# A change to a kernel

A Trainium2 kernel in Tile. Each change is traced through the code before it is run; then its result is given, and at the end why.

## The inputs

From the reference program:

~~~python
D_MODEL = 1024
BATCH = 1
SEQ = 512
DEPTH = 2
N_MIXERS = 2
N_HEADS = 16
HEAD_DIM = D_MODEL // N_HEADS
Q_BLOCK = 128
SSM_GROUP = 16
N_GROUPS = D_MODEL // SSM_GROUP
STATE = 64
D_FF = ((8 * D_MODEL // 3 + 127) // 128) * 128
CONV_W = 3
N_ATTN = (DEPTH + 1) // 2
N_SSM = DEPTH // 2
EPS = 1e-6
DT_MIN = 1e-3
DT_MAX = 1e-1
kernel_name = "hybrid_stickbreak_s5_convffn_adaln"
_drawn_inputs = setup_inputs
def setup_inputs(seed: int = 0) -> dict:
    key = jax.random.key(seed)
    ks = iter(jax.random.split(key, 40))
    nrm = lambda shape, std: jax.random.normal(next(ks), shape, jnp.float32) * std
    D, G, P, H, F = D_MODEL, N_GROUPS, STATE, SSM_GROUP, D_FF
    n_idx = jnp.arange(P, dtype=jnp.float32)
    inp = {}
    inp["x"] = nrm((BATCH, SEQ, D), 1.0)
    inp["c"] = nrm((BATCH, D), 1.0)
    inp["norm_mix"] = 1.0 + nrm((DEPTH, D), 0.02)
    inp["norm_ffn"] = 1.0 + nrm((DEPTH, D), 0.02)
    inp["w_mod"] = nrm((DEPTH, D, 6 * D), 0.5 * D ** -0.5)
    inp["b_mod"] = nrm((DEPTH, 6 * D), 0.02)
    inp["w_qkv"] = nrm((N_ATTN, D, 3 * D), D ** -0.5)
    inp["w_o_attn"] = nrm((N_ATTN, D, D), D ** -0.5)
    inp["w_in_ssm"] = nrm((N_SSM, D, D), D ** -0.5)
    inp["a_re"] = -0.5 + nrm((N_SSM, G, P), 0.01)
    inp["a_im"] = math.pi * n_idx + nrm((N_SSM, G, P), 0.01)
    inp["log_dt"] = jax.random.uniform(next(ks), (N_SSM, G), jnp.float32,
                                       math.log(DT_MIN), math.log(DT_MAX))
    inp["b_re"] = nrm((N_SSM, G, P, H), (2 * H) ** -0.5)
    inp["b_im"] = nrm((N_SSM, G, P, H), (2 * H) ** -0.5)
    inp["c_re"] = nrm((N_SSM, G, H, P), (2 * P) ** -0.5 * 4.0)
    inp["c_im"] = nrm((N_SSM, G, H, P), (2 * P) ** -0.5 * 4.0)
    inp["d_skip"] = nrm((N_SSM, D), 1.0)
    inp["w_glu"] = nrm((N_SSM, D, D), D ** -0.5)
    inp["b_glu"] = nrm((N_SSM, D), 0.02)
    inp["w_o_ssm"] = nrm((N_SSM, D, D), D ** -0.5)
    inp["w_up"] = nrm((DEPTH, D, 2 * F), D ** -0.5)
    inp["conv_w"] = nrm((DEPTH, CONV_W, 2 * F), CONV_W ** -0.5)
    inp["conv_b"] = nrm((DEPTH, 2 * F), 0.02)
    inp["w_down"] = nrm((DEPTH, F, D), F ** -0.5)
    inp["norm_out"] = 1.0 + nrm((D,), 0.02)
    inp["w_fin"] = nrm((D, 2 * D), 0.5 * D ** -0.5)
    inp["b_fin"] = nrm((2 * D,), 0.02)
    return inp
def setup_inputs(seed=0):
    import zlib
    import numpy as np
    out = dict(_drawn_inputs(seed))
    spreads = {}
    factors = {'norm_mix': 8.0,
     'norm_ffn': 7.087,
     'a_re': 64.0,
     'b_im': 2.688,
     'c_im': 2.677,
     'b_glu': 64.0,
     'conv_b': 7.45,
     'norm_out': 8.333,
     'b_re': 2.978,
     'c_re': 2.949,
     'b_fin': 2.902}
    for name, (base, spread) in spreads.items():
        noise = np.random.default_rng([zlib.crc32(name.encode()), seed]).standard_normal(out[name].shape)
        drawn = base * np.exp(spread * noise) if base else spread * noise
        out[name] = __import__('jax').numpy.asarray(drawn.astype(out[name].dtype))
    for name, factor in factors.items():
        out[name] = (out[name] * factor).astype(out[name].dtype)
    return out
~~~

## The kernel

This version passes the check below. Parts that the changes do not touch are left out, as marked.

~~~python
import math
from contextlib import ExitStack, contextmanager
import concourse.bass as bass
import concourse.tile as tile
from concourse import mybir
F32 = mybir.dt.float32
F32R = mybir.dt.float32r
BF16 = mybir.dt.bfloat16
I32 = mybir.dt.int32
AF = mybir.ActivationFunctionType
ALU = mybir.AluOpType
PSUM = bass.MemoryType.PSUM
DRAM = bass.MemoryType.DRAM
P = 128
T = 512
D = 1024
KD = D // P
F = 2816
NF = F // P
NH = 16
HD = 64
NG = 64
NPAIR = NG // 2
CH = 8
NC = T // CH
EPS = 1e-6
NEG = -1.0e30
NW = 5
MIDK = 3
HEADK = 2
UV = 2
NGLU = 4
NU = 4
MIDN = 4
TAIL = 3
_COLS = [("c0", KD), ("norm_mix", 2 * KD), ("norm_ffn", 2 * KD), ("b_mod", 96), ("norm_out", KD),
         ("b_fin", 16), ("b_glu", KD), ("conv_w", 2 * 3 * 2 * NF), ("conv_b", 2 * 2 * NF),
         ("d_skip", KD), ("log_dt", NPAIR), ("a_re", NPAIR), ("a_im", NPAIR)]
_OFF = {}
_n = 0
for _k, _w in _COLS:
    _OFF[_k] = _n
    _n += _w
NSMALL = _n
def trunk(tc, I, out, tap=lambda *a: None):
    with ExitStack() as ctx:
        _trunk(ctx, tc, I, out, tap)
def _trunk(ctx, tc, I, out, tap):
    nc = tc.nc
    V, S, G, PE, SP = nc.vector, nc.scalar, nc.gpsimd, nc.tensor, nc.sync
    def pool(name, bufs=1, **kw):
        return ctx.enter_context(tc.tile_pool(name=name, bufs=bufs, **kw))
# ... lines 53 to 57 left out
    mm = pool("mm", 6, space=PSUM)
    aux = pool("aux", 2, space=PSUM)
    dram = pool("dram", space=DRAM)
    def bank(p=None, name="ps"):
        p = p or mm
        return p.tile([P, 512], F32, tag="b", name=name)
    x = [xp.tile([P, T], F32, tag=f"x{k}", name=f"x{k}") for k in range(KD)]
    small = cp.tile([P, NSMALL], F32, tag="small", name="small")
    consts = cp.tile([P, 272], F32, tag="consts", name="consts")
    gctx = ExitStack()
    gvp = gctx.enter_context(tc.tile_pool(name="gemv", bufs=1, side="right"))
    cact = gvp.tile([P, D], F32, tag="cact", name="cact")
    junk = gvp.tile([P, D], BF16, tag="junk", name="junk")
    crow = wp.tile([P, D], F32, tag="wraw", bufs=3, name="crow")[0:1, :]
# ... lines 72 to 75 left out
    SP.dma_start(small, I["small"])
    ident = consts[:, 0:128]
    maskf = consts[:, 128:256]
    delta = consts[:, 256:272]
    ones = cp.tile([P, P], F32, tag="ones", name="ones")
    V.memset(ones, 1.0)
    epst = cp.tile([P, 1], F32, tag="epst", name="epst")
    V.memset(epst, EPS)
    identb = cp.tile([P, P], BF16, tag="identb", name="identb")
    maskb = cp.tile([P, P], BF16, tag="maskb", name="maskb")
    V.tensor_copy(identb, ident)
    V.tensor_copy(maskb, maskf)
    def sm(name, i=0, n=KD):
        o = _OFF[name] + i
        return small[:, o:o + n]
    def load_w(src, n=D, l_eng=None, name="w"):
        raw = wp.tile([P, D], F32, tag="wraw", bufs=3, name=name + "_r")
        wh = wp.tile([P, D], F32R, tag="wH", bufs=NW, name=name + "_h")
        wl = wp.tile([P, D], F32R, tag="wL", bufs=NW, name=name + "_l")
        SP.dma_start(raw[:, :n], src)
        S.activation(wh[:, :n], raw[:, :n], AF.Copy)
        (l_eng or V).tensor_tensor(wl[:, :n], raw[:, :n], wh[:, :n].bitcast(F32), ALU.subtract)
        return wh, wl
    def mm3(ps, lhs, rhs, start, stop, pinned=False):
        (ah, al), (bh, bl) = lhs, rhs
        ins = PE.matmul(ps, ah, bh, start=start, stop=False)
        if pinned:
            tc.keep_in_program_order(ins)
        PE.matmul(ps, ah, bl, start=False, stop=False)
        PE.matmul(ps, al, bh, start=False, stop=stop)
    def wk(w, k):
        return w[0][:, k * P:(k + 1) * P], w[1][:, k * P:(k + 1) * P]
    raw = cp.tile([P, 112], F32, tag="modraw", name="modraw")
    mod = cp.tile([P, 112], F32, tag="mod", name="mod")
    G.memset(raw, 0.0)
    def gemv_step(col, pinned=True, w=None):
        if w is None:
            w = gvp.tile([P, D], F32, tag="wg", bufs=2, name=f"wg{col}")
        SP.dma_start(w, I["w_modT"][col * P:(col + 1) * P, :])
        ins = V.scalar_tensor_tensor(junk, w, 1.0, cact, ALU.mult, ALU.mult, accum_out=raw[:, col:col + 1])
        if pinned:
            tc.keep_in_program_order(ins)
    def gemv_fin(col, n=KD):
        b = sm("b_mod", col, n) if col < 96 else sm("b_fin", col - 96, n)
        V.tensor_tensor(mod[:, col:col + n], raw[:, col:col + n], b, ALU.add)
    def mcol(l, v, j):
        return l * 48 + v * 8 + j
    bgq = []
    for l, v in [(0, 2), (0, 3), (0, 4), (0, 5)] + [(1, v) for v in range(6)] + [(2, 0), (2, 1)]:
        for j in range(KD):
            bgq.append((mcol(l, v, j), None))
        bgq.append((None, mcol(l, v, 0)))
    def bg(n):
        while n > 0 and bgq:
            c, f = bgq.pop(0)
            if c is None:
                gemv_fin(f)
            else:
                gemv_step(c)
                n -= 1
        if bgq and bgq[0][0] is None:
            gemv_fin(bgq.pop(0)[1])
    def scale_of(name, l, base):
        a = cp.tile([P, KD], F32, tag=f"A{name}{l}", name=f"A{name}{l}")
        V.scalar_tensor_tensor(a, mod[:, base:base + KD], 1.0, sm(name, l * KD), ALU.add, ALU.mult)
        return a
    HALF = (slice(0, T // 2), slice(T // 2, T))
    FULL = slice(0, T)
    def new_acc():
        return np_.tile([P, T], F32, tag="acc", bufs=1, name="acc")
    def acc_sq(acc, k, cr=FULL):
        if k == 0:
            S.activation(acc[:, cr], x[0][:, cr], AF.Square)
        else:
            sq = np_.tile([P, T], F32, tag="sq", bufs=2, name="sq")
            S.activation(sq[:, cr], x[k][:, cr], AF.Square)
            V.tensor_tensor(acc[:, cr], acc[:, cr], sq[:, cr], ALU.add)
    def rstd_new(acc):
        return dict(acc=acc, ps=bank(aux, "stat"), dg=np_.tile([P, T], F32, tag="dg", bufs=1, name="dg"), bc={})
    def pe_pin(ins):
        tc.keep_in_program_order(ins)
    def sqrt_table(acc):
        warm = np_.tile([P, 1], F32, tag="warm", bufs=1, name="warm")
        tc.keep_in_program_order(S.activation(warm, acc[:, 0:1], AF.Sqrt, scale=1.0 / D))
    def rstd_stat(R, cr, pinned=False):
        t0, t1 = cr.start // P, cr.stop // P
        ps, dg = R["ps"], R["dg"]
        for i in range(t0, t1):
            ins = PE.matmul(ps[:, i:i + 1], R["acc"][:, i * P:(i + 1) * P], ones[:, 0:1], start=True, stop=True)
            if pinned:
                pe_pin(ins)
        v, sd, y, t = (np_.tile([P, 4], F32, tag=g, bufs=2, name=g)[:, :t1 - t0] for g in ("nv", "nsd", "ny", "ntm"))
        S.activation(sd, ps[:, t0:t1], AF.Sqrt, bias=epst, scale=1.0 / D)
        V.tensor_scalar(v, ps[:, t0:t1], 1.0 / D, EPS, ALU.mult, ALU.add)
        V.reciprocal(y, sd)
# ... lines 171 to 173 left out
        for i in range(t0, t1):
            V.tensor_scalar(dg[:, i * P:(i + 1) * P], ident, y[:, i - t0:i - t0 + 1], None, ALU.mult)
    def rstd_bc(R, cr, pl, pinned=False):
        bc = bank(pl, "rbc")
        ins = PE.matmul(bc[:, cr], ones, R["dg"][:, cr], start=True, stop=True)
        if pinned:
            pe_pin(ins)
        R["bc"][cr.start] = bc
    def new_h():
        hh = [hp_.tile([P, T], F32R, tag=f"hH{k}", name=f"hH{k}") for k in range(KD)]
        hl = [hp_.tile([P, T], F32R, tag=f"hL{k}", name=f"hL{k}") for k in range(KD)]
        return hh, hl
    pin = {}
    def half_cols(ap, cr):
        return ap.rearrange("p (j c) -> p j c", j=CH)[:, :, cr.start // CH:cr.stop // CH]
    def norm_tile(h, k, bc, a, b, cr=FULL, perm=False):
        n = cr.stop - cr.start
        t = np_.tile([P, T], F32, tag="nt1", bufs=2, name="nt1")[:, :n]
        u = np_.tile([P, T], F32, tag="nt2", bufs=1, name="nt2")[:, :n]
# ... lines 193 to 195 left out
        hf = hh.bitcast(F32)
        src = t
        if perm:
            hh, hl = half_cols(h[0][k], cr), half_cols(h[1][k], cr)
            hf = hh.bitcast(F32)
            u = u.rearrange("p (j c) -> p j c", j=CH)
            src = t.rearrange("p (c j) -> p j c", j=CH)
        act = S.activation(hh, src, AF.Identity, bias=b[:, k:k + 1], scale=a[:, k:k + 1])
        eng = V if k < UV and cr.start == 0 else G
        pin["pool"] = eng.tensor_scalar(u, src, a[:, k:k + 1], b[:, k:k + 1], ALU.mult, ALU.add)
        dve = V.tensor_tensor(hl, u, hf, ALU.subtract)
        if first:
            pin["head"] = [act, pin["pool"], dve]
    @contextmanager
    def behind_head():
        with ExitStack() as st:
            for ins in pin["head"]:
                st.enter_context(tc.issue_after(ins.ins))
            yield
    def resid(mt, ps, gate, cr, acc2, perm):
        xs, pv = x[mt][:, cr], ps[:, cr]
        if perm:
            xs = xs.rearrange("p (c j) -> p j c", j=CH)
            pv = half_cols(ps, cr)
        V.scalar_tensor_tensor(xs, pv, gate, xs, ALU.mult, ALU.add)
        if acc2 is not None:
            acc_sq(acc2, mt, cr)
    def out_proj(wsrc, rhs, gcol, acc2, nm, tail=TAIL, perm=False, n=D, after=lambda: None):
        nk = len(rhs)
        whole = KD - (tail if acc2 is not None else 0)
        def cols(ap, cr):
            return half_cols(ap, cr) if perm and cr != FULL else ap[:, cr]
        def run(ps, w, cr, mid=None):
            for k in range(nk):
                mk = MIDK if nk > 6 else MIDN
                if mid and k == mk:
                    mid()
                mm3(cols(ps, cr), wk(w, k), (cols(rhs[k][0], cr), cols(rhs[k][1], cr)), k == 0, k == nk - 1, bool(mid) and k == mk)
        def gate(mt):
            return mod[:, gcol + mt:gcol + mt + 1]
        for mt in range(whole):
            w = load_w(wsrc(mt), n=n, name=f"{nm}{mt}")
            ps = bank(name=f"{nm}{mt}")
            run(ps, w, FULL)
            resid(mt, ps, gate(mt), FULL, acc2, perm)
            after()
        ws = [(mt, load_w(wsrc(mt), n=n, name=f"{nm}{mt}"), bank(name=f"{nm}{mt}")) for mt in range(whole, KD)]
        if acc2 is None:
            return None
        sqrt_table(acc2)
        R = rstd_new(acc2)
        ca, cb = HALF
        for mt, w, ps in ws:
            run(ps, w, ca)
            resid(mt, ps, gate(mt), ca, acc2, perm)
        rstd_stat(R, ca)
        for mt, w, ps in ws:
            run(ps, w, cb, mid=(lambda: rstd_bc(R, ca, aux, True)) if mt == KD - 1 else None)
            resid(mt, ps, gate(mt), cb, acc2, perm)
        return R
    def ffn(l, R, prep=None):
        b = mod[:, mcol(l, 3, 0):mcol(l, 3, 0) + KD]
        a = scale_of("norm_ffn", l, mcol(l, 4, 0))
        h = new_h()
        acc2 = new_acc()
        with ExitStack() as fc:
            fp = fc.enter_context(tc.tile_pool(name=f"ffn{l}", bufs=1, reuse_waits="tile"))
            def up_w(i, s):
                r = (l * 2 * NF + 2 * i + s) * P
                return load_w(I["w_up"][r:r + P, :], name=f"up{l}_{i}_{s}", l_eng=G if i < 2 else V), bank(name=f"up{l}_{i}_{s}")
            def conv(i, s, ps):
                mt = s * NF + i
                ca = fp.tile([P, T], F32, tag=f"ca{s}", bufs=2, name=f"ca{s}")
                cw = _OFF["conv_w"] + l * 3 * 2 * NF + mt
                cb = _OFF["conv_b"] + l * 2 * NF + mt
                tapw = [small[:, cw + q * 2 * NF:cw + q * 2 * NF + 1] for q in range(3)]
                S.activation(ca, ps, AF.Identity, bias=small[:, cb:cb + 1], scale=tapw[2])
                V.scalar_tensor_tensor(ca[:, 1:], ps[:, :T - 1], tapw[1], ca[:, 1:], ALU.mult, ALU.add)
                V.scalar_tensor_tensor(ca[:, 2:], ps[:, :T - 2], tapw[0], ca[:, 2:], ALU.mult, ALU.add)
                return ca
            def glu(i, j, cg, cv):
                S.activation(cg, cg, AF.Silu)
                m = fp.tile([P, T], F32, tag="gm", bufs=1, name="gm")
                V.tensor_tensor(m, cg, cv, ALU.mult)
                gh = fp.tile([P, T], F32R, tag=f"gH{j}", name=f"gH{i}")
                gl = fp.tile([P, T], F32R, tag=f"gL{j}", name=f"gL{i}")
                S.activation(gh, m, AF.Copy)
                V.tensor_tensor(gl, m, gh.bitcast(F32), ALU.subtract)
                return gh, gl
            i0 = 0
            step = None
            for gi, gn in enumerate((8, 8, 6)):
                gs = []
                i = i0
                if gi == 0:
                    hd = [(q, s) + up_w(q, s) for q in range(2) for s in range(2)]
                    for cr in HALF:
                        for k in range(KD):
                            if cr.start == 0 and k == 2:
                                rstd_stat(R, HALF[1], True)
                            if cr.start == 0 and k == 6:
                                rstd_bc(R, HALF[1], mm, True)
                            norm_tile(h, k, R["bc"][cr.start], a, b, cr)
                            for _, _, w, ps in hd:
                                mm3(ps[:, cr], wk(w, k), (h[0][k][:, cr], h[1][k][:, cr]), k == 0, k == KD - 1)
                    for q in range(2):
                        gs.append(glu(q, q, *(conv(q, s, hd[2 * q + s][3]) for s in range(2))))
                    i = 2
                    step = prep(fc) if prep else (lambda: None)
                for i in range(i, i0 + gn):
                    av = []
                    for s in range(2):
                        with behind_head() if i < 4 else ExitStack():
                            w, ps = up_w(i, s)
                        for k in range(KD):
                            mm3(ps, wk(w, k), (h[0][k], h[1][k]), k == 0, k == KD - 1)
                        av.append(conv(i, s, ps))
                    gs.append(glu(i, i - i0, *av))
                    bg(3)
                    step()
                def after():
                    bg(1)
                    step()
                R2 = out_proj(lambda mt: I["w_down"][(l * KD + mt) * P:(l * KD + mt + 1) * P, i0 * P:(i0 + gn) * P], gs, mcol(l, 5, 0),
                         acc2 if gi == 2 else None, f"dn{l}_{gi}_", tail=TAIL, n=gn * P, after=after)
                i0 += gn
            while step():
                pass
        return R2
    def attention(acc):
        with ExitStack() as ac:
            ap = ac.enter_context(tc.tile_pool(name="attn", bufs=1, reuse_waits="tile"))
            R = rstd_new(acc)
            rstd_stat(R, FULL)
            rstd_bc(R, FULL, aux)
            psb = R["bc"][0]
            rb = np_.tile([P, T], F32, tag="sq", bufs=2, name="rb")
            S.activation(rb, psb, AF.Copy)
            h = new_h()
            a = cp.tile([P, KD], F32, tag="Amix0", name="Amix0")
            vb = [bank(mm if i < 6 else aux, f"v{i}") for i in range(8)]
            wgs = ap.tile([P, 4, D], F32, tag="vn", name="wgs")
            for k in range(KD):
                gemv_step(mcol(0, 1, k), False, wgs[:, (2 * k) % 4, :])
                gemv_step(mcol(0, 0, k), k == 0, wgs[:, (2 * k + 1) % 4, :])
                gemv_fin(mcol(0, 1, k), 1)
                gemv_fin(mcol(0, 0, k), 1)
                V.scalar_tensor_tensor(a[:, k:k + 1], mod[:, mcol(0, 1, k):mcol(0, 1, k) + 1], 1.0, sm("norm_mix", k, 1), ALU.add, ALU.mult)
                norm_tile(h, k, rb if k > 1 else psb, a, mod[:, 0:KD])
                w = load_w(I["w_v"][k * P:(k + 1) * P, :], name=f"wv{k}", l_eng=G)
                for i in range(8):
                    nb, tt = divmod(i, 4)
                    mm3(vb[i], (h[0][k][:, tt * P:(tt + 1) * P], h[1][k][:, tt * P:(tt + 1) * P]),
                        (w[0][:, nb * 512:(nb + 1) * 512], w[1][:, nb * 512:(nb + 1) * 512]), k == 0, k == KD - 1)
            vn = ap.tile([P, 4, D], F32, tag="vn", name="vn")
            for i in range(8):
                nb, tt = divmod(i, 4)
                dst = vn[:, tt, nb * 512:(nb + 1) * 512]
                if i % 2:
                    V.tensor_copy(dst, vb[i])
                else:
                    S.activation(dst, vb[i], AF.Copy)
            tap("vn", vn)
            scale = HD ** -0.5
            oT = [None] * 8
            def proj(pr):
                r = []
                for s, nm in enumerate("qk"):
                    w = load_w(I["w_qk"][(2 * pr + s) * P:(2 * pr + s + 1) * P, :], name=f"w{nm}{pr}", l_eng=G if s else V)
                    ps = bank(name=f"{nm}{pr}")
                    for k in range(KD):
                        mm3(ps, wk(w, k), (h[0][k], h[1][k]), k == 0, k == KD - 1)
                    if s:
                        th, tl = (ap.tile([P, T], F32R, tag=g, bufs=2, name=f"{g}{pr}") for g in ("kH", "kL"))
                    else:
                        th, tl = (np_.tile([P, T], F32, tag=g, bufs=2, name=f"q_{g}{pr}").bitcast(F32R) for g in ("sq", "nt1"))
                    S.activation(th, ps, AF.Copy)
                    V.tensor_tensor(tl, ps, th.bitcast(F32), ALU.subtract)
                    r.append((th, tl))
                return r
            def att(pr, qT, kT):
                w = [[None] * 4 for _ in range(2)]
                for i in range(4):
                    n = (i + 1) * P
                    zs = []
                    for h2 in range(2):
                        r = slice(h2 * HD, (h2 + 1) * HD)
                        z = bank(aux, f"z{pr}_{i}_{h2}")
                        m = max(n, 2 * P)
                        for qp, kp in ((0, 0), (0, 1), (1, 0)):
                            PE.matmul(z[:, :m], qT[qp][r, i * P:(i + 1) * P], kT[kp][r, :m], start=qp + kp == 0, stop=False)
                        zs.append(z)
                    for h2 in range(2):
                        PE.matmul(zs[h2][:, i * P:n], identb, maskb, start=False, stop=True)
                    for h2 in range(2):
                        be = ap.tile([P, T], F32, tag="be", bufs=8, name="be")
                        om = ap.tile([P, T + 1], F32, tag="om", bufs=4, name="om")
                        S.activation(be[:, :n], zs[h2][:, :n], AF.Sigmoid, scale=scale)
                        S.activation(om[:, :n], zs[h2][:, :n], AF.Sigmoid, scale=-scale)
                        G.memset(om[:, n:n + 1], 1.0)
                        V.tensor_tensor_scan(om[:, :n][:, ::-1], om[:, :n][:, ::-1], om[:, :n][:, ::-1], 1.0, ALU.mult, ALU.bypass)
                        G.tensor_tensor(be[:, :n], be[:, :n], om[:, 1:n + 1], ALU.mult)
                        w[h2][i] = be
                wT = [[None] * 3 for _ in range(2)]
                for gi, js in enumerate(((0,), (1,), (2, 3))):
                    for h2 in range(2):
                        pt = bank(name=f"t{pr}_{h2}_{gi}")
                        c = 0
                        for j in js:
                            for i in range(j, 4):
                                PE.transpose(pt[:, c:c + P], w[h2][i][:, j * P:(j + 1) * P], ident)
                                c += P
                        t = ap.tile([P, T], F32, tag="wT", bufs=4, name="wT")
                        if h2:
                            V.tensor_copy(t[:, :c], pt[:, :c])
                        else:
                            S.activation(t[:, :c], pt[:, :c], AF.Copy)
                        wT[h2][gi] = t
                po = bank(name=f"o{pr}")
                for j in range(4):
                    for h2 in range(2):
                        src = wT[h2][min(j, 2)]
                        src = src[:, 256:384] if j == 3 else src[:, :T - j * P]
                        hd = (2 * pr + h2) * HD
                        PE.matmul(po[h2 * HD:(h2 + 1) * HD, j * P:], vn[:, j, hd:hd + HD], src, start=j == 0, stop=j == 3)
                o = ap.tile([P, T], F32, tag=f"o{pr}", name=f"oT{pr}")
                S.activation(o, po, AF.Copy)
                tap(f"o{pr}", o)
                oT[pr] = o
            qk = proj(0)
            for pr in range(8):
                nxt = proj(pr + 1) if pr < 7 else None
                att(pr, *qk)
                qk = nxt
                bg(3)
            oh, ol = new_h()
            for k in range(KD):
                S.activation(oh[k], oT[k], AF.Copy)
                V.tensor_tensor(ol[k], oT[k], oh[k].bitcast(F32), ALU.subtract)
            acc2 = new_acc()
            R = out_proj(lambda mt: I["w_oa"][mt * P:(mt + 1) * P, :], list(zip(oh, ol)), mcol(0, 2, 0), acc2, "wo")
        return R
    sB = dram.tile([8, P, 2, 512], F32, tag="sB", name="sB")
    sC = dram.tile([8, P, 2, 4 * 144], F32, tag="sC", name="sC")
    sT = dram.tile([8, P, 8, P], F32, tag="sT", name="sT")
    sR = dram.tile([8, P, 4, 256], F32, tag="sR", name="sR")
    def ssm_prep(fc):
        pp = fc.enter_context(tc.tile_pool(name="prep", bufs=1, reuse_waits="tile"))
        E = G
        def v32(tag, n=NPAIR, dt=F32, bufs=1):
            return pp.tile([P, n], dt, tag=tag, bufs=bufs, name=tag)
        def expo(dst, src, tg):
            xx, k, r, p = (v32(f"e{q}") for q in range(4))
            ki = v32("eki", dt=I32)
            MAGIC = 12582912.0
            V.tensor_scalar(xx, src, -87.0, 88.0, ALU.max, ALU.min)
            V.tensor_scalar(k, xx, 1.4426950408889634, MAGIC, ALU.mult, ALU.add)
            V.tensor_scalar(k, k, MAGIC, None, ALU.subtract)
# ... lines 454 to 462 left out
        def gen():
# ... lines 464 to 473 left out
            MAGIC = 12582912.0
# ... lines 475 to 478 left out
            V.scalar_tensor_tensor(r, k, -3.019916050561233e-07, r, ALU.mult, ALU.add)
            V.tensor_scalar(r, r, 3.1415925, -3.1415925, ALU.min, ALU.max)
            S.activation(si, r, AF.Sin)
            V.scalar_tensor_tensor(r, r, -1.0, r, ALU.mult, ALU.max)
            V.tensor_scalar(r, r, -1.0, math.pi / 2, ALU.mult, ALU.add)
            S.activation(co, r, AF.Sin)
            tmp, tmp2 = v32("c1"), v32("c2")
            def cmul(orr, oi, ar, ai, br, bi, t1, t2, e=E):
                e.tensor_tensor(t1, ar, br, ALU.mult)
                e.tensor_tensor(t2, ai, bi, ALU.mult)
                e.tensor_tensor(orr, t1, t2, ALU.subtract)
                e.tensor_tensor(t1, ar, bi, ALU.mult)
                e.tensor_tensor(t2, ai, br, ALU.mult)
                e.tensor_tensor(oi, t1, t2, ALU.add)
            pw = pp.tile([P, 2, 9, NPAIR], F32, tag="pw", name="pw")
# ... lines 494 to 500 left out
            er = pp.tile([P, 6, 2, NPAIR], F32, tag="er", name="er")
            def sq(d, sr, si_):
                cmul(d[:, 0, :], d[:, 1, :], sr, si_, sr, si_, tmp, tmp2)
# ... lines 504 to 528 left out
            pt_ = tc1.enter_context(tc.tile_pool(name="prept", bufs=1, reuse_waits="tile"))
            HP = NPAIR // 2
            for hb in range(2):
                ps_ = slice(hb * HP, (hb + 1) * HP)
                tb = pt_.tile([P, 2, HP, NC], F32, tag="tb", name="tb")
                tt = pt_.tile([P, 2, HP, 32], F32, tag="tt", name="tt")
                E.memset(tb[:, 0, :, 0:1], 1.0)
                E.memset(tb[:, 1, :, 0:1], 0.0)
                for q in range(6):
# ... lines 538 to 540 left out
                    if q > 3:
                        yield
                def put(slot, ap):
                    SP.dma_start(sR[hb * 4:(hb + 1) * 4, :, slot, :].rearrange("b p n -> p b n"), ap.rearrange("p (b q) c -> p b (q c)", b=4))
                put(0, tb[:, 0])
                put(1, tb[:, 1])
                ns = pt_.tile([P, HP, NC], F32, tag="rho", name="ns")
                E.tensor_scalar(ns, tb[:, 1], -1.0, 0.0, ALU.mult, ALU.add)
                put(2, ns)
                rho = pt_.tile([P, HP, NC], F32, tag="rho", name="rho")
# ... lines 551 to 556 left out
            pb = tc2.enter_context(tc.tile_pool(name="prepb", bufs=1, reuse_waits="tile"))
            kza = pb.tile([P, 2, 112 + P], F32, tag="kz", name="kz")
            E.memset(kza[:, :, :112], 0.0)
            pwb = pp.tile([P, 2, NPAIR, 8], F32, tag="pwb", name="pwb")
# ... lines 561 to 563 left out
            for bi in range(8):
                qs = slice(bi * 4, bi * 4 + 4)
                bc = pb.tile([P, 4, 4, 16], F32, tag="bc", bufs=1, name="bc")
                for q, nm in enumerate(("b_re", "b_im", "c_re", "c_im")):
                    SP.dma_start(bc[:, q, :, :].rearrange("p a b -> p (a b)"), I[nm][:, bi * 64:(bi + 1) * 64])
                def br(ap, n):
                    return ap.rearrange("p (q o) -> p q o", o=1).to_broadcast([P, 4, n])
                bb = pb.tile([P, 2, 4, 16], F32, tag="bb", bufs=2, name="bb")
                t1 = pb.tile([P, 4 * 144], F32, tag="t1", name="t1")
                t2 = pb.tile([P, 4 * 144], F32, tag="t2", name="t2")
                def v3(t, n):
                    return t[:, :4 * n].rearrange("p (q o) -> p q o", q=4)
                cmul(bb[:, 0], bb[:, 1], bc[:, 0], bc[:, 1], br(fr[:, qs], 16), br(fi[:, qs], 16), v3(t1, 16), v3(t2, 16))
                bl = pb.tile([P, 2, 4, 8, 16], F32, tag="bl", name="bl")
                cl = pb.tile([P, 2, 4, 9, 16], F32, tag="cl", name="cl")
                def v4(t, a):
                    return t[:, :4 * a * 16].rearrange("p (q a h) -> p q a h", q=4, a=a)
                def pv(ri):
                    return pwb[:, ri, qs, :].rearrange("p q (a o) -> p q a o", o=1).to_broadcast([P, 4, 8, 16])
                def bv(ri):
                    return bb[:, ri].rearrange("p q (o h) -> p q o h", o=1).to_broadcast([P, 4, 8, 16])
                cmul(bl[:, 0], bl[:, 1], bv(0), bv(1), pv(0), pv(1), v4(t1, 8), v4(t2, 8))
                yield
                def cpv(ri):
                    v = pw[:, ri, :, qs].rearrange("p a q -> p q a")
                    return v.rearrange("p q (a o) -> p q a o", o=1).to_broadcast([P, 4, 9, 16])
                def cv(ri):
                    return bc[:, 2 + ri].rearrange("p q (o h) -> p q o h", o=1).to_broadcast([P, 4, 9, 16])
# ... lines 592 to 600 left out
                bt = pb.tile([P, 2, 512], F32, tag="bt", name="bt")
                for ri in range(2):
                    pt = bank(aux, f"pt{bi}_{ri}")
                    for q in range(4):
                        PE.transpose(pt[:, q * P:(q + 1) * P], bl[:, ri, q].rearrange("p a h -> p (a h)"), ident)
                    S.activation(bt[:, ri, :], pt, AF.Copy)
                SP.dma_start(sB[bi].rearrange("p r n -> p (r n)"), bt.rearrange("p r n -> p (r n)"))
                yield
                bd = pb.tile([P, 2, 4, 32], F32, tag="bd", name="bd")
                E.memset(bd, 0.0)
                for g2 in range(2):
                    rr = slice(g2 * 64, g2 * 64 + 64)
                    E.tensor_copy(bd[rr, :, :, g2 * 16:g2 * 16 + 16], bb[rr])
                pk = bank(aux, f"pk{bi}")
                for ri in range(2):
                    for q in range(4):
                        PE.matmul(pk[q * 32:(q + 1) * 32, :P], bd[:, ri, q, :], cl[:, ri, q, 0:8, :].rearrange("p a h -> p (a h)"), start=ri == 0, stop=ri == 1)
                kz = kza[:, bi % 2, :]
                S.activation(kz[:, 112:], pk[:, :P], AF.Copy)
                V.scalar_tensor_tensor(kz[:, 112:128], delta, sm("d_skip", bi, 1), kz[:, 112:128], ALU.mult, ALU.add)
                for j in range(8):
# ... lines 622 to 626 left out
        def step():
            try:
                with tc.issue_after(pin["pool"].ins):
                    next(g)
                return True
            except StopIteration:
                return False
        return step
    sU = dram.tile([8, CH, P, NC], F32, tag="sU", name="sU")
    def ssm(R):
        b = mod[:, mcol(1, 0, 0):mcol(1, 0, 0) + KD]
        a = scale_of("norm_mix", 1, mcol(1, 1, 0))
        h = new_h()
        with ExitStack() as zc:
            zp = zc.enter_context(tc.tile_pool(name="ssz", bufs=1, reuse_waits="tile"))
            zf = [zp.tile([P, T], F32, tag=f"z{k}", name=f"z{k}") for k in range(KD)]
            with ExitStack() as sc:
                sp = sc.enter_context(tc.tile_pool(name="ssm", bufs=1, reuse_waits="tile"))
# ... lines 645 to 647 left out
                def tick(cost):
                    owed[0] += cost
                    if dense and owed[0] >= owed[1]:
                        owed[0] -= owed[1]
                        dense.pop(0)()
                def st_load(bi):
                    d = blk[bi]
                    d["B"] = sp.tile([P, 2, 512], F32, tag="pB", bufs=2, name="pB")
                    d["R"] = sp.tile([P, 4, 256], F32, tag="pR", bufs=2, name="pR")
                    d["T"] = sp.tile([P, 8, P], F32, tag="pT", bufs=2, name="pT")
                    d["C"] = sp.tile([P, 2, 4, 144], F32, tag="pC", bufs=2, name="pC")
                    SP.dma_start(d["B"].rearrange("p r n -> p (r n)"), sB[bi].rearrange("p r n -> p (r n)"))
                    SP.dma_start(d["R"].rearrange("p r n -> p (r n)"), sR[bi].rearrange("p r n -> p (r n)"))
                    SP.dma_start(d["T"].rearrange("p r n -> p (r n)"), sT[bi].rearrange("p r n -> p (r n)"))
                    SP.dma_start(d["C"].rearrange("p r q n -> p (r q n)"), sC[bi].rearrange("p r n -> p (r n)"))
                def u_out(bi, ps):
                    d = blk[bi]
                    ut = sp.tile([P, T], F32, tag="ut", bufs=2, name="ut")
                    S.activation(ut, ps, AF.Copy)
                    SP.dma_start(sU[bi].rearrange("j p c -> p j c"), ut.rearrange("p (j c) -> p j c", j=CH))
                    u = d["u"] = sp.tile([P, 8, NC], F32, tag="u", bufs=NU, name="u")
                    SP.dma_start(u.rearrange("p g c -> p (g c)"), sU[bi].rearrange("j (h g) c -> (j h) (g c)", g=8))
                def st_scan(bi):
                    d = blk[bi]
                    u = d["u"]
                    pv = bank(aux, name=f"pv{bi}")
                    for q in range(4):
                        for ri in range(2):
                            for g2 in range(2):
                                PE.matmul(pv[g2 * 64:g2 * 64 + 64, ri * 256 + q * 64:ri * 256 + q * 64 + 64],
                                          d["B"][:, ri, q * P + g2 * 64:q * P + g2 * 64 + 64], u[:, 2 * q + g2, :], start=True, stop=True)
                                tick(0.07)
                    R = d["R"]
                    v2 = pv.rearrange("p (r n) -> p r n", r=2)
                    cosb = R[:, 0:1, :].to_broadcast([P, 2, 256])
                    def tmp(tag):
                        return sp.tile([P, 2, 256], F32, tag=tag, name=tag)
# ... lines 685 to 693 left out
                    st = d["st"] = sp.tile([P, 2, 4, NC], F32, tag="st", bufs=2, name="st")
# ... lines 695 to 698 left out
                def st_out(bi):
# ... lines 700 to 713 left out
                    yn = d["yn"] = sp.tile([P, 8, 4, 16], F32, tag="yn", bufs=2, name="yn")
                    S.activation(yn.rearrange("p i q h -> p q i h"), py.rearrange("p (q i h) -> p q i h", q=4, i=8), AF.Copy)
                def st_tr(bi):
                    yn = blk[bi]["yn"]
                    pz = bank(aux, f"pz{bi}")
                    for i in range(8):
                        for g2 in range(2):
                            rr = slice(g2 * 64, g2 * 64 + 64)
                            PE.matmul(pz[rr, i * NC:(i + 1) * NC], yn[rr, i].rearrange("p q h -> p (q h)"), ident[rr, g2 * 64:g2 * 64 + 64], start=True, stop=True)
                            tick(0.07)
                    S.activation(zf[bi], pz, AF.Gelu_apprx_tanh)
                    tap(f"z{bi}", zf[bi])
                def u_w(bi):
                    return load_w(I["w_in"][bi * P:(bi + 1) * P, :], name=f"win{bi}", l_eng=G)
                def stage(s_, n_dense):
                    cost = 1.12 * (s_ < 8) + 2.9 * (0 <= s_ - 1 < 8) + 1.12 * (0 <= s_ - 2 < 8)
                    owed[0], owed[1] = 0.0, cost / max(1, n_dense)
                    if s_ < 8:
                        st_scan(s_)
                    if 0 <= s_ - 1 < 8:
                        st_out(s_ - 1)
                    if s_ + 1 < 8:
                        st_load(s_ + 1)
                    if 0 <= s_ - 2 < 8:
                        st_tr(s_ - 2)
                    flush()
                def flush():
                    while dense:
                        dense.pop(0)()
# ... lines 743 to 755 left out
                def u_units(bi):
                    with behind_head():
                        w = u_w(bi)
                    ps = bank(name=f"u{bi}")
                    def unit(k):
                        mm3(ps, wk(w, k), (h[0][k], h[1][k]), k == 0, k == KD - 1)
                        if k == KD - 1:
                            u_out(bi, ps)
                    dense.extend(lambda k=k: unit(k) for k in range(KD))
# ... lines 765 to 771 left out
                def glu_units(k):
                    w = load_w(I["w_gluk"][k * P:(k + 1) * P, :], n=NGLU * P, name=f"wglk{k}", l_eng=G)
                    S.activation(zh[0][k], zf[k], AF.Copy)
                    V.tensor_tensor(zh[1][k], zf[k], zh[0][k].bitcast(F32), ALU.subtract)
                    dense.extend(lambda mt=mt: mm3(gb[mt], wk(w, mt), (zh[0][k], zh[1][k]), k == 0, k == KD - 1) for mt in range(NGLU))
# ... lines 777 to 779 left out
            gp = zc.enter_context(tc.tile_pool(name="ssg", bufs=1, reuse_waits="tile"))
            gz = []
            for mt in range(KD):
# ... lines 783 to 789 left out
                sg = gp.tile([P, T], F32, tag="sg", bufs=2, name="sgl")
                S.activation(sg, ps, AF.Sigmoid, bias=sm("b_glu", mt, 1))
                V.tensor_tensor(sg, sg, zf[mt], ALU.mult)
                gh = gp.tile([P, T], F32R, tag=f"gzH{mt}", name=f"gzH{mt}")
                gl = gp.tile([P, T], F32R, tag=f"gzL{mt}", name=f"gzL{mt}")
# ... lines 795 to 798 left out
            R = out_proj(lambda mt: I["w_os"][mt * P:(mt + 1) * P, :], gz, mcol(1, 2, 0), acc2, "wos", perm=True)
# ... lines 800 to 807 left out
    R = attention(acc)
    for k in range(KD):
        tap(f"x1_{k}", x[k])
    R = ffn(0, R, prep=ssm_prep)
# ... lines 812 to 815 left out
    R = ssm(R)
    for k in range(KD):
        tap(f"x3_{k}", x[k])
    R = ffn(1, R)
    a = scale_of("norm_out", 0, mcol(2, 1, 0))
    b = mod[:, mcol(2, 0, 0):mcol(2, 0, 0) + KD]
    with tc.tile_pool(name="fin", bufs=1, reuse_waits="tile") as op:
        rstd_stat(R, HALF[1])
        rstd_bc(R, HALF[1], mm)
        for cr in HALF:
            for k in range(KD):
                t = op.tile([P, T // 2], F32, tag="t", bufs=4, name="ft")
                o = op.tile([P, T // 2], F32, tag="o", bufs=16, name="fo")
# ... lines 829 to 836 left out
    def pack(w):
        k, m = w.shape
        return w.reshape(k // P, P, m // P, P).transpose(2, 1, 0, 3).reshape(m, k)
    def vec(v):
        return v.reshape(-1, P).T
    def pairs(v):
        return v.reshape(NPAIR, 2 * 64).T
    def pairs16(v):
        return v.reshape(NPAIR, P, 16).transpose(1, 0, 2).reshape(P, NPAIR * 16)
    i = {k: np.asarray(v) for k, v in i.items()}
    g = np.arange(D).reshape(8, 4, 2, 16)
    perm = g.transpose(0, 2, 1, 3).reshape(D)
# ... lines 849 to 892 left out
def kernel(**inputs):
# ... lines 894 to 898 left out
    aps = {k: nc.dram_tensor(f"in_{k}_dram", arrays[f"in_{k}_dram"].shape, F32, kind="ExternalInput").ap()
           for k in (n[3:-5] for n in arrays)}
    out = nc.dram_tensor("out_0_dram", (D, T), F32, kind="ExternalOutput").ap()
# ... lines 902 to 907 left out
~~~

## The check

Each version is built for the chip and then run in the instruction-level simulator with its race detector on. The run must end, and the outputs must be finite and agree with the reference within bounds. A version can fail by a data race, a semaphore race, a deadlock, NaN or inf, wrong values, a read of memory that it has not written, or a refusal by the build. The simulator fills memory that was never written with NaN and refuses most reads of bytes that still belong to an earlier tile. Tile gives a tile its slot at its first write; tiles of one tag take their slots in the order in which the code first writes them, while other ready work may be reordered; a deadlock over slots is found when the kernel is built. The race detector takes semaphore waits and drains, with what follows from them, as order. Queue order serves between TensorE's matmuls and transposes, except in the row-tile case below; on another engine it does not order a compute instruction's write after an earlier compute instruction's read, whatever the distance. It also counts as data races, when nothing orders them, two engines on one PSUM bank and 32-partition quadrant, reads included; two matmuls from different row tiles of one tiling mode into one bank and quadrant; and two Pool instructions in which different Q7 cores both read or both write the same 16 partitions, the cores being counted from each operand's start partition. A wait on an engine's compute instruction covers its earlier compute instructions. Most reads of SBUF or PSUM bytes last written under another tensor's name are refused, padding included.

## Change 1, to the kernel above

~~~diff
--- before.py
+++ after.py
@@ -31,6 +31,8 @@
 UV = 2
 NGLU = 4
 NU = 4
+NPRE = 4
+NWT = 4
 MIDN = 4
 TAIL = 3
 _COLS = [("c0", KD), ("norm_mix", 2 * KD), ("norm_ffn", 2 * KD), ("b_mod", 96), ("norm_out", KD),
@@ -220,13 +222,13 @@
         V.scalar_tensor_tensor(xs, pv, gate, xs, ALU.mult, ALU.add)
         if acc2 is not None:
             acc_sq(acc2, mt, cr)
-    def out_proj(wsrc, rhs, gcol, acc2, nm, tail=TAIL, perm=False, n=D, after=lambda: None):
+    def out_proj(wsrc, rhs, gcol, acc2, nm, tail=TAIL, perm=False, n=D, after=lambda: None, part=()):
         nk = len(rhs)
         whole = KD - (tail if acc2 is not None else 0)
         def cols(ap, cr):
             return half_cols(ap, cr) if perm and cr != FULL else ap[:, cr]
-        def run(ps, w, cr, mid=None):
-            for k in range(nk):
+        def run(ps, w, cr, mid=None, k0=0):
+            for k in range(k0, nk):
                 mk = MIDK if nk > 6 else MIDN
                 if mid and k == mk:
                     mid()
@@ -234,9 +236,11 @@
         def gate(mt):
             return mod[:, gcol + mt:gcol + mt + 1]
         for mt in range(whole):
-            w = load_w(wsrc(mt), n=n, name=f"{nm}{mt}")
-            ps = bank(name=f"{nm}{mt}")
-            run(ps, w, FULL)
+            if mt < len(part):
+                w, ps, k0 = part[mt]
+            else:
+                w, ps, k0 = load_w(wsrc(mt), n=n, name=f"{nm}{mt}"), bank(name=f"{nm}{mt}"), 0
+            run(ps, w, FULL, k0=k0)
             resid(mt, ps, gate(mt), FULL, acc2, perm)
             after()
         ws = [(mt, load_w(wsrc(mt), n=n, name=f"{nm}{mt}"), bank(name=f"{nm}{mt}")) for mt in range(whole, KD)]
@@ -358,13 +362,15 @@
             tap("vn", vn)
             scale = HD ** -0.5
             oT = [None] * 8
+            qk = [None] * 8
+            wts = [None] * 8
             def proj(pr):
-                r = []
-                for s, nm in enumerate("qk"):
-                    w = load_w(I["w_qk"][(2 * pr + s) * P:(2 * pr + s + 1) * P, :], name=f"w{nm}{pr}", l_eng=G if s else V)
-                    ps = bank(name=f"{nm}{pr}")
-                    for k in range(KD):
-                        mm3(ps, wk(w, k), (h[0][k], h[1][k]), k == 0, k == KD - 1)
+                units, r = [], []
+                qk[pr] = r
+                def unit(s, w, ps, k):
+                    mm3(ps, wk(w, k), (h[0][k], h[1][k]), k == 0, k == KD - 1)
+                    if k < KD - 1:
+                        return
                     if s:
                         th, tl = (ap.tile([P, T], F32R, tag=g, bufs=2, name=f"{g}{pr}") for g in ("kH", "kL"))
                     else:
@@ -372,68 +378,114 @@
                     S.activation(th, ps, AF.Copy)
                     V.tensor_tensor(tl, ps, th.bitcast(F32), ALU.subtract)
                     r.append((th, tl))
-                return r
-            def att(pr, qT, kT):
-                w = [[None] * 4 for _ in range(2)]
-                for i in range(4):
-                    n = (i + 1) * P
-                    zs = []
+                for s, nm in enumerate("qk"):
+                    w = load_w(I["w_qk"][(2 * pr + s) * P:(2 * pr + s + 1) * P, :], name=f"w{nm}{pr}", l_eng=G if s else V)
+                    ps = bank(name=f"{nm}{pr}")
+                    units += [lambda s=s, w=w, ps=ps, k=k: unit(s, w, ps, k) for k in range(KD)]
+                return units
+            def z_row(pr, i):
+                qT, kT = qk[pr]
+                if i == 0:
+                    wts[pr] = [[None] * 4 for _ in range(2)]
+                n = (i + 1) * P
+                m = max(n, 2 * P)
+                zs = []
+                for h2 in range(2):
+                    r = slice(h2 * HD, (h2 + 1) * HD)
+                    z = bank(aux, f"z{pr}_{i}_{h2}")
+                    for qp, kp in ((0, 0), (0, 1), (1, 0)):
+                        PE.matmul(z[:, :m], qT[qp][r, i * P:(i + 1) * P], kT[kp][r, :m], start=qp + kp == 0, stop=False)
+                    zs.append(z)
+                for h2 in range(2):
+                    PE.matmul(zs[h2][:, i * P:n], identb, maskb, start=False, stop=True)
+                for h2 in range(2):
+                    be = ap.tile([P, T], F32, tag="be", bufs=8, name="be")
+                    om = ap.tile([P, T + 1], F32, tag="om", bufs=4, name="om")
+                    S.activation(be[:, :n], zs[h2][:, :n], AF.Sigmoid, scale=scale)
+                    S.activation(om[:, :n], zs[h2][:, :n], AF.Sigmoid, scale=-scale)
+                    G.memset(om[:, n:n + 1], 1.0)
+                    V.tensor_tensor_scan(om[:, :n][:, ::-1], om[:, :n][:, ::-1], om[:, :n][:, ::-1], 1.0, ALU.mult, ALU.bypass)
+                    G.tensor_tensor(be[:, :n], be[:, :n], om[:, 1:n + 1], ALU.mult)
+                    wts[pr][h2][i] = be
+            wT = {}
+            def t_grp(pr, gi):
+                js = ((0,), (1,), (2, 3))[gi]
+                for h2 in range(2):
+                    pt = bank(name=f"t{pr}_{h2}_{gi}")
+                    c = 0
+                    for j in js:
+                        for i in range(j, 4):
+                            PE.transpose(pt[:, c:c + P], wts[pr][h2][i][:, j * P:(j + 1) * P], ident)
+                            c += P
+                    t = ap.tile([P, T], F32, tag="wT", bufs=NWT, name="wT")
+                    if h2:
+                        V.tensor_copy(t[:, :c], pt[:, :c])
+                    else:
+                        S.activation(t[:, :c], pt[:, :c], AF.Copy)
+                    wT[pr, h2, gi] = t
+            po = {}
+            def av(pr, js):
+                if 0 in js:
+                    po[pr] = bank(name=f"o{pr}")
+                for j in js:
                     for h2 in range(2):
-                        r = slice(h2 * HD, (h2 + 1) * HD)
-                        z = bank(aux, f"z{pr}_{i}_{h2}")
-                        m = max(n, 2 * P)
-                        for qp, kp in ((0, 0), (0, 1), (1, 0)):
-                            PE.matmul(z[:, :m], qT[qp][r, i * P:(i + 1) * P], kT[kp][r, :m], start=qp + kp == 0, stop=False)
-                        zs.append(z)
-                    for h2 in range(2):
-                        PE.matmul(zs[h2][:, i * P:n], identb, maskb, start=False, stop=True)
-                    for h2 in range(2):
-                        be = ap.tile([P, T], F32, tag="be", bufs=8, name="be")
-                        om = ap.tile([P, T + 1], F32, tag="om", bufs=4, name="om")
-                        S.activation(be[:, :n], zs[h2][:, :n], AF.Sigmoid, scale=scale)
-                        S.activation(om[:, :n], zs[h2][:, :n], AF.Sigmoid, scale=-scale)
-                        G.memset(om[:, n:n + 1], 1.0)
-                        V.tensor_tensor_scan(om[:, :n][:, ::-1], om[:, :n][:, ::-1], om[:, :n][:, ::-1], 1.0, ALU.mult, ALU.bypass)
-                        G.tensor_tensor(be[:, :n], be[:, :n], om[:, 1:n + 1], ALU.mult)
-                        w[h2][i] = be
-                wT = [[None] * 3 for _ in range(2)]
-                for gi, js in enumerate(((0,), (1,), (2, 3))):
-                    for h2 in range(2):
-                        pt = bank(name=f"t{pr}_{h2}_{gi}")
-                        c = 0
-                        for j in js:
-                            for i in range(j, 4):
-                                PE.transpose(pt[:, c:c + P], w[h2][i][:, j * P:(j + 1) * P], ident)
-                                c += P
-                        t = ap.tile([P, T], F32, tag="wT", bufs=4, name="wT")
-                        if h2:
-                            V.tensor_copy(t[:, :c], pt[:, :c])
-                        else:
-                            S.activation(t[:, :c], pt[:, :c], AF.Copy)
-                        wT[h2][gi] = t
-                po = bank(name=f"o{pr}")
-                for j in range(4):
-                    for h2 in range(2):
-                        src = wT[h2][min(j, 2)]
+                        src = wT[pr, h2, min(j, 2)]
                         src = src[:, 256:384] if j == 3 else src[:, :T - j * P]
                         hd = (2 * pr + h2) * HD
-                        PE.matmul(po[h2 * HD:(h2 + 1) * HD, j * P:], vn[:, j, hd:hd + HD], src, start=j == 0, stop=j == 3)
-                o = ap.tile([P, T], F32, tag=f"o{pr}", name=f"oT{pr}")
-                S.activation(o, po, AF.Copy)
-                tap(f"o{pr}", o)
-                oT[pr] = o
-            qk = proj(0)
-            for pr in range(8):
-                nxt = proj(pr + 1) if pr < 7 else None
-                att(pr, *qk)
-                qk = nxt
+                        PE.matmul(po[pr][h2 * HD:(h2 + 1) * HD, j * P:], vn[:, j, hd:hd + HD], src, start=j == 0, stop=j == 3)
+                if 3 in js:
+                    o = ap.tile([P, T], F32, tag=f"o{pr}", name=f"oT{pr}")
+                    S.activation(o, po[pr], AF.Copy)
+                    tap(f"o{pr}", o)
+                    oT[pr] = o
+            def window(pr, units):
+                g = math.ceil(len(units) / 4)
+                def fill():
+                    for _ in range(min(g, len(units))):
+                        units.pop(0)()
+                pv = pr - 1
+                fill()
+                if pv >= 0:
+                    t_grp(pv, 0)
+                    t_grp(pv, 1)
+                if pr < 8:
+                    z_row(pr, 0)
+                fill()
+                if pv >= 0:
+                    av(pv, (0, 1))
+                    t_grp(pv, 2)
+                if pr < 8:
+                    z_row(pr, 1)
+                fill()
+                if pv >= 0:
+                    av(pv, (2, 3))
+                if pr < 8:
+                    z_row(pr, 2)
+                fill()
+                if pr < 8:
+                    z_row(pr, 3)
+            for u in proj(0):
+                u()
+            for pr in range(7):
+                window(pr, proj(pr + 1))
                 bg(3)
             oh, ol = new_h()
-            for k in range(KD):
+            def split(k):
                 S.activation(oh[k], oT[k], AF.Copy)
                 V.tensor_tensor(ol[k], oT[k], oh[k].bitcast(F32), ALU.subtract)
+            def wsrc(mt):
+                return I["w_oa"][mt * P:(mt + 1) * P, :]
+            part = [(load_w(wsrc(mt), name=f"wo{mt}"), bank(name=f"wo{mt}")) for mt in range(NPRE)]
+            def wo_units(ks):
+                return [lambda mt=mt, k=k: mm3(part[mt][1], wk(part[mt][0], k), (oh[k], ol[k]), k == 0, False) for mt in range(NPRE) for k in ks]
+            for k in range(6):
+                split(k)
+            window(7, wo_units(range(6)))
+            split(6)
+            window(8, wo_units((6,)))
+            split(7)
             acc2 = new_acc()
-            R = out_proj(lambda mt: I["w_oa"][mt * P:(mt + 1) * P, :], list(zip(oh, ol)), mcol(0, 2, 0), acc2, "wo")
+            R = out_proj(wsrc, list(zip(oh, ol)), mcol(0, 2, 0), acc2, "wo", part=[(w, ps, 7) for w, ps in part])
         return R
     sB = dram.tile([8, P, 2, 512], F32, tag="sB", name="sB")
     sC = dram.tile([8, P, 2, 4 * 144], F32, tag="sC", name="sC")
~~~

### Trace

1. The diff in order.
 - Constants `NPRE = 4` and `NWT = 4` are new.
 - `out_proj` gains `part`, and `run` gains `k0`. A tile in `part` brings its own weights, its own bank and a first k.
 - `proj` becomes a list of 16 closures that fill `qk[pr]`.
 - `att` is split into `z_row` (aux banks, tags "be", "om"), `t_grp` (mm banks, tag "wT") and `av` (mm bank o, tile `o{pr}`).
 - `window(pr, units)` interleaves pair pr's rows, pair pr-1's transposes and AV, and the filler units.
 - The driver loop is now `for pr in range(7)` with `bg(3)`, followed by window(7) and window(8), which carry output projection units.
 - `out_proj` gets `part` with k0 = 7.

2. `qk` contents. Can `qT, kT = qk[pr]` meet a short list? proj(0) is run in full before the loop. In window 0 there are 16 units, so g = 4, and the four fills run 16 units. The q pair is appended at the end of fill 2 and the k pair at the end of fill 4. Window 1's `z_row(1, 0)` therefore unpacks two entries. Window 6 fills qk[7], which window 7 uses. The closures bind s, w, ps and k by default arguments, so each unit gets its own values.

3. Tags "sq"/"nt1" and "kH"/"kL", two slots each. q(pr+1) is written in fill 2 of window pr, while q(pr) is still needed and q(pr-1) had its last reader in `z_row(pr-1, 3)`. That makes two live. k(pr+1) comes in fill 4, with k(pr) live until row 3, so two again. `acc_sq` takes "sq" only after row 3 of pair 7.

4. Tag "be", 8 slots. Pair 0 takes all eight. In window 1, `t_grp(0, 0)` is the last reader of row 0's two tiles, and `t_grp(0, 1)` the last reader of row 1's. Then `z_row(1, 0)` takes two and `z_row(1, 1)` two. `t_grp(0, 2)` reads rows 2 and 3 before `z_row(1, 2)` is written. At every point the slot wanted is freed by a PE instruction that stands earlier. "om" has four slots and each is dropped after its Pool multiply.

5. Tag "wT", 4 slots. Groups 0 and 1 take four. `av(pv, (0, 1))` comes before `t_grp(pv, 2)`, and its j = 0 and j = 1 matmuls are the last readers of those four. Group 2 takes two, read by `av(pv, (2, 3))`. No cycle appears.

6. mm banks, 6 slots, first writes in code order. Window 7 has 24 units in mt-major order, g = 6, so each fill is one mt. The order is wo0, t6 x4, wo1, o6, t6 x2, wo2, wo3. At `t6_*_2` the holders are wo0, wo1 and o6, which leaves three slots. At wo3 the long holders are wo0 to wo2, with o6 going out by its copy. Window 8 holds wo0 to wo3, leaving two banks: the t tiles rotate through them, then o7 takes one and t7_0_2 and t7_1_2 pass through the other. Each t bank is freed by an ACT or DVE copy whose wT slot is available by step 5. `out_proj` mt = 4 takes a bank once o7 or a t bank has been copied.

7. Weight slots, NW = 5. `part` holds four. q7's and k7's weights have their last readers in window 6. `whole` is 5, so mt = 4 uses the fifth slot, and wo5 to wo7 follow the release of wo0 onwards. Nothing is stuck.

8. Accumulation of the wo groups. The first matmul has `k == 0` as start, k = 1 to 5 run in window 7, k = 6 in window 8, and k = 7 in `run(..., k0=7)` with stop. Each group owns a whole bank, so no other group's `first_mm` clears its bits, which the Trainium skill's PSUM page says happens over a whole bank and the quadrants written. All eight k are added exactly once.

9. `split` order. split(0..5) reads oT[0..5], and oT[5] is set in window 6. split(6) follows window 7 and split(7) follows window 8. `new_h()` reuses hH/hL, whose last readers are proj 7's units in window 6. The oh and ol writes precede the units that read them.

10. What left with the old loop? It ran `for pr in range(8)` with `bg(3)` inside, eight calls and 24 gemv columns. The new loop makes seven calls, and neither window(7) nor window(8) is followed by one. Does anything need the last three columns? `bgq` opens with (0,2), (0,3), (0,4), (0,5), eight columns each, then a fin entry. A fin does not lower n. Calls 1 to 3 cover (0,2) and one column of (0,3), calls 4 to 6 reach 18 columns, and call 7 reaches 21. So 8 + 8 + 5: (0,4) has columns j = 0..4 done in `raw`, j = 5..7 not, and its `gemv_fin` is still queued. Previously the 24th column was followed by `if bgq and bgq[0][0] is None: gemv_fin(...)`, which wrote mod for (0,4).

11. Who reads (0,4) next? `out_proj` for "wo" has the default `after`, a no-op, and gates with (0,2), which is complete. Then `ffn(0, R, ...)` begins with `a = scale_of("norm_ffn", l, mcol(0, 4, 0))`, whose DVE instruction reads `mod[:, 32:40]`. The first `bg` in ffn stands in the loop from i = 2, after this read. Only `raw` is memset; `mod` is not. The only printed writer of those eight columns is `gemv_fin(32)`, which now comes later in the code. Tile orders the later write behind the read, so it cannot come to the rescue.

12. Could an unseen line write them? The lines before `R = attention(acc)` are partly left out, and no use of them is guessed at. The old count of 24 matches exactly the three vectors needed through the start of ffn(0), which fits no other call existing.

13. Consequence of the read: the columns hold the simulator's NaN fill. `a` would be NaN in all eight columns, and `norm_tile` would multiply every h tile by it. The fault's first event is the read of bytes never written.

14. Weighing. Slots, banks, weights and accumulation close. The fault in steps 10 and 11 holds on every schedule, since program order fixes the dependency. The forecast is a read of unwritten `mod` columns at `scale_of` in ffn(0), with NaN following as the next most likely label.

Verdict before the run: it reads memory that it has not written, or goes out of bounds (chance of passing: 4 in 100).

### Result

The version read memory that it had not written, or went out of bounds.

~~~text
RuntimeError: Attempt to read data for sbuf tensor mod_114 (id: 24) accessed memory that's uninitialized
~~~

## Trying a fix

Steps 10 and 11 found it: `mod_114` is the `mod` tile, and seven `bg(3)` calls stop at 21 columns, before `gemv_fin(32)`. A repair can supply the eighth call before `ffn(0)`; after `window(7, ...)` restores its old place, one call per pair.

~~~diff
--- before.py
+++ after.py
@@ -482,4 +482,5 @@
                 split(k)
             window(7, wo_units(range(6)))
+            bg(3)
             split(6)
             window(8, wo_units((6,)))
~~~

The eighth call takes columns j = 5, 6, 7 of (0, 4) and then runs `gemv_fin(32)`, so `mod[:, 32:40]` is written before `scale_of` reads it. It needs only the two "wg" slots and `junk`, as before, and no PSUM bank. The remaining risk is a fault that the early stop hid, in the wo banks across windows 7 and 8 or in later code. The counts for the wo banks close, so a pass is likely. Chance of passing: 90 in 100.

The patched version passed the check.

The run confirms the missing eighth `bg(3)` as the fault; the patched version was not run on a chip. The patch cures it: the vector is written before its read, and every part of the change stays. No other printed place needs the same mend. The try's "restores its old place" is not exact: the old eighth call stood after all of `att(7)`, while the new one stands after `window(7, ...)`, before pair 7's transposes and AV in window 8; it still comes before `ffn(0)`, which is what the read needs. The forecast's "needs only the two "wg" slots and `junk`" is too narrow: `gemv_step` also reads `cact` and writes `raw`.

## Why change 1 failed

Tile keeps program order between a read and a later write, and cannot supply an earlier write that the code does not make. The message reports the read of unwritten `mod` bytes; the code shows which write was missing. Before the change, eight trips of the old loop and the closing `if bgq and bgq[0][0] is None` protected the read. A chip would be harmed too, by the code: the scale would be built from leftover bytes (not run).

The trace in hindsight. Steps 10 and 11 decided it, and their numbers hold when recounted. Step 12 is an inference about lines left out; that no hidden line had written all of these columns before the read is borne out by the message, taken together with the pass of the patched version. The patched version differs by one `bg(3)`, so its build and its run in the simulator, not a chip, also support the closings on slots, banks, weights and accumulation in steps 2 to 9.

To carry over. When a restructured loop loses a trip or peels its last ones, count the calls of every background queue drained inside it, and check that the final write of each vector read next is taken from the queue and issued before that read in the code.
